# A change to a kernel

A Trainium2 kernel in raw Bass. Each change is traced through the code before it is run; then its result is given, and at the end why.

## The inputs

From the reference program:

~~~python
D_MODEL = 1024
BATCH = 1
SEQ = 1024
DEPTH = 2
GRID_W = 64
CTX_LEN = 256
CHUNK = 64
LN_EPS = 1e-5
GLA_WIDTH = D_MODEL // 2
GLA_HEADS = 4
GLA_DV = GLA_WIDTH // GLA_HEADS
GLA_DK = GLA_DV // 2
GLA_GATE_RANK = 16
GLA_GATE_NORM = 16.0
GLA_SIZES = (GLA_HEADS * GLA_DK, GLA_HEADS * GLA_DK, GLA_WIDTH, GLA_WIDTH, GLA_GATE_RANK, GLA_GATE_RANK)
GLA_COLS = sum(GLA_SIZES)
RWKV_WIDTH = D_MODEL // 2
RWKV_HEAD_DIM = 64
RWKV_HEADS = RWKV_WIDTH // RWKV_HEAD_DIM
RWKV_DECAY_RANK = 64
RWKV_ICLR_RANK = 64
RWKV_DECAY_SCALE = 0.6065306597
RWKV_GN_EPS = 64e-5
RWKV_SIZES = (RWKV_WIDTH, RWKV_WIDTH, RWKV_WIDTH, RWKV_WIDTH, RWKV_DECAY_RANK, RWKV_DECAY_RANK, RWKV_ICLR_RANK, RWKV_ICLR_RANK)
RWKV_COLS = sum(RWKV_SIZES)
EVEN_IN = GLA_COLS + RWKV_COLS
EVEN_OUT = GLA_WIDTH + RWKV_WIDTH
MLSTM_INNER = 2 * D_MODEL
MLSTM_HEADS = 4
MLSTM_DH = MLSTM_INNER // MLSTM_HEADS
QKV_BLOCK = 4
CONV_K = 3
kernel_name = 'hybrid_gla_rwkv7_mlstm_prefix_flow_block'
~~~

The reference program's inputs, by name, type and shape:

~~~text
x: float32 [1, 1024, 1024]
c: float32 [1, 1024]
ctx: float32 [1, 256, 1024]
c_ctx: float32 [1024]
mod_w: float32 [2, 1024, 3072]
mod_b: float32 [2, 3072]
ln_g: float32 [2, 1024]
ln_b: float32 [2, 1024]
e_w_in: float32 [1, 1024, 3872]
e_w_out: float32 [1, 1024, 1024]
gla_wa2_f: float32 [1, 16, 256]
gla_ba_f: float32 [1, 256]
gla_wa2_b: float32 [1, 16, 256]
gla_ba_b: float32 [1, 256]
gla_norm_g: float32 [1, 128]
rwkv_mu: float32 [1, 2304]
rwkv_w0_f: float32 [1, 512]
rwkv_ww2_f: float32 [1, 64, 512]
rwkv_w0_b: float32 [1, 512]
rwkv_ww2_b: float32 [1, 64, 512]
rwkv_a0_f: float32 [1, 512]
rwkv_wa2_f: float32 [1, 64, 512]
rwkv_a0_b: float32 [1, 512]
rwkv_wa2_b: float32 [1, 64, 512]
rwkv_k_k: float32 [1, 512]
rwkv_k_a: float32 [1, 512]
rwkv_r_k: float32 [1, 512]
rwkv_gn_g: float32 [1, 512]
rwkv_gn_b: float32 [1, 512]
o_w_in: float32 [1, 1024, 4096]
o_w_out: float32 [1, 2048, 1024]
ml_conv_w: float32 [1, 3, 3, 1, 2048]
ml_conv_b: float32 [1, 2048]
ml_wq: float32 [1, 512, 4, 4]
ml_wk: float32 [1, 512, 4, 4]
ml_wv: float32 [1, 512, 4, 4]
ml_wi_f: float32 [1, 6144, 4]
ml_bi_f: float32 [1, 4]
ml_wf_f: float32 [1, 6144, 4]
ml_bf_f: float32 [1, 4]
ml_wi_b: float32 [1, 6144, 4]
ml_bi_b: float32 [1, 4]
ml_wf_b: float32 [1, 6144, 4]
ml_bf_b: float32 [1, 4]
ml_norm_g: float32 [1, 2048]
ml_skip: float32 [1, 2048]
~~~

## The kernel

This version passes the check below. Parts that the changes do not touch are left out, as marked.

~~~python
from itertools import count as count_from
from contextlib import ExitStack, contextmanager
import numpy as np
import concourse.bass as bass
from concourse import mybir
F32 = mybir.dt.float32
F32R = mybir.dt.float32r
I32 = mybir.dt.int32
ALU = mybir.AluOpType
ACT = mybir.ActivationFunctionType
P = 128
D = 1024
# ... lines 13 to 23 left out
EPS_GN = 64e-5
# ... lines 25 to 85 left out
        self.eng, self.sem, self.n = eng, sem, 0
# ... lines 87 to 106 left out
V_GBA = V_MULR + 2
# ... lines 108 to 111 left out
GCOLS = 3 * D // GROUPS4
# ... lines 113 to 125 left out
def mod_columns(dve, G, bank, layer):
    src = G.PS[:, bank:bank + 2, :].rearrange("p a b -> p (a b)")[:, 0:GCOLS].rearrange("p (i g r) -> p g i r", g=GROUPS4, r=32)
# ... lines 128 to 138 left out
def front_phase(nc, A, G, xnat, hi, lo, w, wlr, win):
    with ExitStack() as ctx:
        def sb(n, s):
            return ctx.enter_context(nc.sbuf_tensor(n, s, F32))
# ... lines 143 to 145 left out
def front_program(nc, A, G, xnat, hi, lo, w, wlr, win, modw, modb, modrow, gates_sb, full, rows, c_rows, cols1):
# ... lines 147 to 153 left out
    sems = ("consts x_in c_in c_ps rows_in zeroed modb_in w0 w1 w2 w3 mod_k cols cols_sb cond_sb mod_ps mod_row vec_ps vec_sb gates_ps gate_row "
            "gate_ps gate_sb stored w_in small_in turned taken hi_ok lo_dve lo_pool")
    with phase(nc, sems) as (block, s):
# ... lines 157 to 163 left out
        def _(sp):
            def load(i):
                if i >= 4:
                    sp.wait_ge(s["mod_k"], i - 3)
                if i < KT:
                    sp.dma_start(ring[i % 4], A.mod_w[0, i * P:(i + 1) * P, 0:2 * D]).then_inc(ring_in[i % 4], 16)
                else:
                    k = 2 * (i - KT)
                    sp.dma_start(ring[i % 4].rearrange("p (k n) -> p k n", k=2),
                                 A.mod_w[0, k * P:(k + 2) * P, 2 * D:].rearrange("(k p) n -> p k n", p=P)).then_inc(ring_in[i % 4], 16)
            sp.dma_start(G.cst[:], A.consts[:, 0:G.ends[0]]).then_inc(s["consts"], 16)
            for i in range(KT):
                load(i)
            sp.dma_start(xnat[:, 0:CTXCH, :], A.ctx[0].rearrange("(c p) d -> p c d", p=P)).then_inc(s["x_in"], 16)
            sp.dma_start(xnat[:, CTXCH:NCH, :], A.x[0].rearrange("(c p) d -> p c d", p=P)).then_inc(s["x_in"], 16)
# ... lines 179 to 195 left out
        def _(pe):
# ... lines 197 to 214 left out
            pe.wait_ge(s["consts"], 16)
# ... lines 216 to 223 left out
            pe.wait_ge(s["x_in"], 32)
# ... lines 225 to 418 left out
def values_phase(nc, A, G, hi, lo, free, win, w, wh, wl, wvh, wvl, wlr):
# ... lines 420 to 424 left out
    sems = ("w_in0 w_in1 first_hi first_lo hi_ok lo_pool lr_ps lg_ok m_in0 m_in1 mod_k zeroed modb_in mod_row vec_ps vec_sb gate_ps gate_sb "
            "v_ps v_sb v_out0 v_out1 small step")
    with phase(nc, sems) as (block, s):
# ... lines 428 to 544 left out
def project_phase(nc, A, G, xnat, hi, lo, LW, LA):
    win = A.p["e_w_in"][0].rearrange("(k p) n -> p k n", p=P)
    with ExitStack() as ctx:
        def sb(n, s, t=F32):
            return ctx.enter_context(nc.sbuf_tensor(n, s, t))
# ... lines 550 to 556 left out
        with nc.sbuf_tensor("w_v_hi", [P, KT, 4 * P], F32R) as wvh, nc.sbuf_tensor("w_v_lo", [P, KT, 4 * P], F32R) as wvl:
# ... lines 558 to 586 left out
        sems = ("w_in0 w_in1 hi_ok lo_ok prod evicted mixed posted stored0 stored1 step consts lr_in k_in r_in v_in "
                "pp_ps by_act by_dve sq_ok c_ok ln_ok root e_ok pl_ok ready0 ready1 rk_ok kh_ok st0 st1 st_pl st_bonus pstep half_ok blk_st")
        with phase(nc, sems) as (block, s):
# ... lines 590 to 609 left out
            def _(sp):
# ... lines 611 to 613 left out
                def blocks_away(p, d):
                    sp.wait_ge(s["by_dve"], BY_DVE.index((f"blk{d}", p, 1)) + 1)
                    for i in range(2):
                        for k in range(4):
                            sp.dma_start(A.blk_d[2 * p + i, d, 10 * k:10 * k + 10].rearrange("b s t -> s b t"),
                                         blk[32 * k:32 * k + 32, 5 * i:5 * i + 5].rearrange("s c h t -> s (c h) t")).then_inc(s["blk_st"], 16)
# ... lines 620 to 625 left out
                def prep_io(n):
# ... lines 627 to 629 left out
                    if k == 1 and p:
                        blocks_away(p - 1, 1)
                    if k == 0:
                        if p == 0:
                            load_wab(0)
                        if p:
                            sp.wait_ge(s["kh_ok"], p)
                            sp.dma_start(K, A.v0_d[p - 1]).then_inc(s["v_in"], 16)
                            for i, (at, x) in enumerate(((S_AT, sg[1]), (S_BT, kk), (S_KT, kt[1]), (S_RT, rt[1]))):
# ... lines 639 to 644 stand in the diff
                            in_memory(sp, 2 + 4 * p)
                            sp.dma_start(K, A.k0_d[p]).then_inc(s["k_in"], 16)
                            in_memory(sp, 3 + 4 * p)
                            if p:
                                sp.wait_ge(s["rk_ok"], p)
                            sp.dma_start(R, A.r0_d[p]).then_inc(s["r_in"], 16)
# ... lines 651 to 658 left out
                sp.dma_start(G.cst_pair[:], A.consts[:, G.ends[2]:G.ends[3]]).then_inc(s["consts"], 16)
                for n in range(last + 1):
# ... lines 661 to 663 left out
                            sp.wait_ge(s["lo_ok"], n)
                        load_w(sp, n + 2, w_in[n % 2])
                    prep_io(n)
                    if n - 1 in STORED0:
                        made(sp, n - 1)
# ... lines 669 to 675 stand in the diff
                    sp.wait_ge(st[d], 4 * 64)
                sp.wait_ge(s["st_pl"], 64)
                sp.wait_ge(s["st_bonus"], 64)
                sp.wait_ge(s["blk_st"], 16 * 16 * 4)
            @block.tensor
            def _(pe):
# ... lines 682 to 713 left out
                for n in range(last + 1):
# ... lines 715 to 719 left out
                    for i in range(3):
# ... lines 721 to 723 left out
                        for name, p in PREP_PE.get((n, i), []):
                            if name == "w0":
                                pe.wait_ge(s["lr_in"], 64 * (p + 1))
                                if p == 0:
                                    pe.wait_ge(s["posted"], count(POSTED0, 0))
                                    pe.wait_ge(s["mixed"], 2)
                                    pe.wait_ge(s["consts"], 16)
# ... lines 731 to 743 left out
            def _(act):
# ... lines 745 to 754 left out
                def sigmoids(p, d):
                    if p:
                        act.wait_ge(st[d], 64 * p)
                    for name, dst, j in ((f"w{d}", sg[d], J_W0 + d), (f"a{d}", aa[d], J_A0 + d)):
                        for i in range(3):
# ... lines 760 to 762 left out
                            act.activation(dst[:, t], PS[:, bank, 0:m], ACT.Sigmoid, bias=col(p, j)).then_inc(s["by_act"], 1)
# ... lines 764 to 787 left out
                for n in range(last + 1):
# ... lines 789 to 793 left out
                    src = flat(PS, 3 * (n % 2))
                    if n in MIXED0:
# ... lines 796 to 798 left out
                        act.activation(raw[:, m % 2], src, ACT.Copy).then_inc(s["evicted"], 1)
                    else:
                        slot_free(act, n)
                        if kind == "gg":
                            act.activation(out(n), src, ACT.Silu).then_inc(s["evicted"], 1)
                        else:
                            act.activation(out(n), src, ACT.Copy, scale=0.125 if kind == "gq" else 1.0).then_inc(s["evicted"], 1)
# ... lines 806 to 921 left out
HC = NCH // 2
# ... lines 923 to 926 left out
def block32(k):
    return slice(32 * k, 32 * k + 32)
def rwkv_units(nc, A, G):
    with ExitStack() as ctx:
        def sb(n, s):
            return ctx.enter_context(nc.sbuf_tensor(n, s, F32))
# ... lines 933 to 936 left out
        G.cst_rwkv = sb("cst_rwkv", [P, G.ends[4] - G.ends[3]])
        U, Ut, tmp = sb("blocks", [P, 32, 32]), sb("blocks_t", [P, 32, 32]), sb("block_tmp", [P, 256])
        XQ, XE = sb("inv_first", [P, NCH, 64]), sb("inv_other", [P, NCH, 32])
        Y32, Y64 = sb("y32", [P, NCH, 32]), sb("y64", [P, NCH, 64])
        WU = [sb(f"wu{i}", [P, 4, P]) for i in range(2)]
        QT, GT, HS = sb("QT", [P, NCH, 2, P]), sb("GT", [P, NCH, 2, 64]), sb("HS", [P, NCH, 2, 64])
        Y, yc, sq = sb("Y_rwkv", [P, T]), sb("y_centered", [P, T]), sb("y_square", [P, T])
        S = sb("S_rwkv", [P, 2, NCH, 64])
        bonus, sG = sb("bonus_in", [P, T]), sb("sG_in", [P, T])
        PL, cols = sb("PL_all", [P, 4, 2, NCH]), sb("pair_cols_all", [P, 4, NPAIR])
# ... lines 947 to 953 stand in the diff
            return m // HC, m % NCH
        def half_chunks(n):
            return range(HC * n, HC * n + HC)
        def slots(n):
            return slice(HC * (n % 2), HC * (n % 2) + HC)
        def part(c, at, d=0, n=P):
            return C[:, c, at + P * d:at + P * d + n]
        def diag(d, n, k, j):
            return N[block32(k), 0, d, slots(n), :, block32(j)]
        def pieces(i):
            off, w = PIECES[i]
            return slice(off, off + w), w
        def out_bank(m):
# ... lines 967 to 972 stand in the diff
                    n, c = chunk(m)
# ... lines 974 to 984 stand in the diff
                def blocks_out(n):
                    def away(src, dst, sem):
                        for d in range(2):
                            sp.dma_start(dst[n, d].rearrange("b s t -> b (s t)"),
                                         src[64 * d:64 * d + 40].rearrange("b s t -> b (s t)")).then_inc(sem, 16)
                    sp.wait_ge(s["inv_ok"], n + 1)
                    away(U, A.inv_d, s["zu_st"])
                    sp.wait_ge(s["zt_ok"], n + 1)
                    away(Ut, A.invt_d, s["zt_st"])
                def blocks_back(n):
# ... lines 995 to 1016 stand in the diff
                def store(p):
                    sp.wait_ge(s["fin"], 3 * (p + 1))
                    sp.dma_start(A.yT_d[p + 4], yc[:]).then_inc(s["st"], 16)
                def gla_in():
                    sp.dma_start(G.lg[:], A.lg_d).then_inc(s["gla_in"], 16)
                    for d in range(2):
                        sp.dma_start(G.wa2[16 * d:16 * d + 16, :, 64 * d:64 * d + 64],
# ... lines 1024 to 1032 stand in the diff
                for m in half_chunks(1):
                    load(m)
                extras(0)
                blocks_out(0)
                blocks_in(1)
                blocks_back(0)
                sp.wait_ge(s["wa_zero"], 1)
                gla_in()
                for n in range(HALVES):
                    if n + 2 < HALVES:
                        for m in half_chunks(n + 2):
                            sp.wait_ge(s["out_dve"], m - NCH + 1)
                            load(m)
# ... lines 1046 to 1048 left out
                    if n + 1 < HALVES:
                        blocks_out(n + 1)
                        if n + 2 < HALVES:
                            blocks_in(n + 2)
# ... lines 1053 to 1057 left out
            def _(pe):
# ... lines 1059 to 1067 left out
                def bx(m):
                    n, c = chunk(m)
                    pe.wait_ge(ld[c], 32 * (m // NCH + 1))
                    if m % HC == 0 and n >= 2:
                        pe.wait_ge(s["wu_sb"], HC * (n - 1))
                    elif m:
                        pe.wait_ge(s["bx_sb"], m)
                    scores(m, S_BT, 0).then_inc(s["bx_ps"], 1)
                def kx(m):
                    n, c = chunk(m)
                    if m % HC == 0 and n >= 2:
                        pe.wait_ge(s["out_dve"], HC * (n - 1))
                        pe.wait_ge(s["out_act"], HC * (n - 1))
                    elif m:
                        pe.wait_ge(s["kx_sb"], m)
                    scores(m, S_KT, 2).then_inc(s["kx_ps"], 1)
                def nat(m):
                    n, c = chunk(m)
                    if m:
                        pe.wait_ge(s["nat_sb"], m)
# ... lines 1088 to 1091 left out
                    last.then_inc(s["nat_ps"], 1)
                def z(m):
                    n, c = chunk(m)
                    pe.wait_ge(s["kx_sb"], m + 1)
                    pe.wait_ge(s["nat_sb"], m + 1)
                    if m:
                        pe.wait_ge(s["z_sb"], m)
                    for d in range(2):
                        for h in range(2):
                            last = pe.matmul(PS[:, 6, (2 * d + h) * 64:(2 * d + h + 1) * 64], AR[m % 2][:, h, d, 0],
                                             part(c, S_V + 64 * h, 0, 64), start=True, stop=True)
                    last.then_inc(s["z_ps"], 1)
# ... lines 1104 to 1110 stand in the diff
                        pe.wait_ge(s["wu_sb"], HC * n)
                    for j in range(HC):
                        for h in range(2):
                            i = 2 * j + h
                            c = slots(n).start + j
                            for b in range(2):
                                for d in range(2):
                                    k1, k2 = PAIRED[d][b]
                                    first = XQ[block32(k1), i, 32 * (k1 % 2):32 * (k1 % 2) + 32] if b == d else XE[block32(k1), i]
                                    last = pe.matmul(PS[block32(k2), 0, 32 * i:32 * i + 32], N[block32(k1), 0, d, c, h, block32(k2)],
                                                     first, start=True, stop=True)
                    last.then_inc(s["y32_ps"], 1)
                def d32(n):
                    pe.wait_ge(s["y32_sb"], n + 1)
                    for j in range(HC):
                        for h in range(2):
                            i = 2 * j + h
                            c = slots(n).start + j
                            for d in range(2):
                                k1, k2 = PAIRED[d][d]
                                last = pe.matmul(PS[block32(k2), 1, 32 * i:32 * i + 32], N[block32(k2), 0, d, c, h, block32(k2)],
                                                 Y32[block32(k2), i], start=True, stop=True)
                    last.then_inc(s["d32_ps"], 1)
                def t32(n):
                    if n + 1 == HALVES:
                        pe.wait_ge(s["out_dve"], HC * n)
                        pe.wait_ge(s["out_act"], HC * n)
                    for j in range(HC):
                        for h in range(2):
                            i = 2 * j + h
                            c = slots(n).start + j
                            for b in range(2):
                                for d in range(2):
                                    k1, k2 = PAIRED[d][b]
                                    last = pe.matmul(PS[block32(k1), 2, 32 * i:32 * i + 32], Y32[block32(k2), i],
                                                     N[block32(k2), 0, d, c, h, block32(k2)], start=True, stop=True)
                    last.then_inc(s["t32_ps"], 1)
                def y64(n):
                    pe.wait_ge(s["d32_sb"], n + 1)
                    for j in range(HC):
                        for h in range(2):
                            i = 2 * j + h
                            c = slots(n).start + j
                            for d in range(2):
                                r1, r2 = HALVED[d]
                                last = pe.matmul(PS[r2, 3 + i // 8, 64 * (i % 8):64 * (i % 8) + 64], N[r1, 0, d, c, h, r2],
                                                 XQ[r1, i], start=True, stop=True)
                    last.then_inc(s["y64_ps"], 1)
                def t64(n):
                    pe.wait_ge(s["y64_sb"], n + 1)
                    pe.wait_ge(s["t32_sb"], n + 1)
                    if n + 1 < HALVES:
                        pe.wait_ge(s["z_sb"], HC * (n + 2))
                    for j in range(HC):
# ... lines 1165 to 1172 left out
                def wu(m):
                    n, c = chunk(m)
                    if m % HC == 0:
                        pe.wait_ge(s["t64_dve"], n + 1)
                        pe.wait_ge(s["t64_act"], n + 1)
                    elif m % HC >= 2:
# ... lines 1179 to 1186 left out
                def out(m):
                    n, c = chunk(m)
                    pe.wait_ge(s["wu_sb"], m + 1)
                    pe.wait_ge(s["rk_sb"], m + 1)
# ... lines 1191 to 1307 left out
            def _(act):
                def nat(m):
                    n, c = chunk(m)
                    act.wait_ge(s["nat_ps"], m + 1)
                    act.activation(C[:, c, S_BT:S_RT], PS[:, 4, :], ACT.Copy)
                    act.activation(C[:, c, S_AT:S_BT], PS[:, 5, 0:2 * P], ACT.Copy)
                    act.activation(part(c, S_V), PS[:, 5, 2 * P:3 * P], ACT.Copy).then_inc(s["nat_sb"], 1)
                def y32(n):
                    act.wait_ge(s["y32_ps"], n + 1)
                    act.activation(Y32[:].rearrange("p i n -> p (i n)"), PS[:, 0, 0:32 * NCH], ACT.Copy).then_inc(s["y32_sb"], 1)
                def t32(n):
                    act.wait_ge(s["t32_ps"], n + 1)
                    for d in range(2):
                        for k1, k2 in PAIRED[d]:
                            last = act.activation(diag(d, n, k1, k2), PS[block32(k1), 2, 0:32 * NCH].rearrange("p (c h n) -> p c h n", h=2, n=32),
# ... lines 1323 to 1329 left out
                def wu(m):
# ... lines 1331 to 1333 left out
                    act.activation(WU[m % 2][:].rearrange("p u n -> p (u n)"), PS[:, m % HC % 2, :], ACT.Copy).then_inc(s["wu_sb"], 1)
# ... lines 1335 to 1346 left out
                def root(p, i):
                    t, w = pieces(i)
                    act.wait_ge(s["vr_ps"], 3 * p + i + 1)
                    act.activation(sq[:, t], PS[:, 7, 0:w], ACT.Ln, scale=1.0 / 64, bias=eps[:]).then_inc(s["vr_sb"], 1)
                    if i == 2:
                        act.wait_ge(s["vr_sb"], 3 * (p + 1))
# ... lines 1353 to 1358 stand in the diff
                def use_stage(n):
                    p = (n - 2) // 2 if n % 2 == 0 and n else None
                    t32(n)
                    t64(n)
                    wu(HC * n)
                    for j, m in enumerate(half_chunks(n)):
                        if j + 1 < HC:
                            wu(m + 1)
                        out(m)
                        if p is not None and 1 <= j <= 3:
                            square(p, j - 1)
                        if p is not None and j >= 3:
# ... lines 1371 to 1378 stand in the diff
                    else:
                        y32(n)
                    use_stage(n)
                for i in range(3):
                    square(3, i)
                for i in range(3):
                    root(3, i)
# ... lines 1386 to 1397 stand in the diff
                        pool.wait_ge(s["zt_st"], 32 * n)
                    step.link(pool.memset(U[:].rearrange("b s t -> b (s t)")[0:104, 0:32 * 32:33], 1.0))
                    for k in range(30, 0, -1):
                        w = 31 - k
                        prod = tmp[0:104, 0:k * w].rearrange("b (i j) -> b i j", i=k)
                        step.link(pool.tensor_tensor(prod, U[0:104, 0:k, k:k + 1].broadcast_to([104, k, w]),
                                                     U[0:104, k:k + 1, k + 1:32].broadcast_to([104, k, w]), ALU.mult))
                        ins = pool.tensor_tensor(U[0:104, 0:k, k + 1:32], U[0:104, 0:k, k + 1:32], prod, ALU.add)
                        if k > 1:
                            step.link(ins)
                        else:
                            step.publish(ins, s["inv_ok"], n + 1)
                    pool.tensor_copy(Ut[0:104], U[0:104].rearrange("b s t -> b t s")).then_inc(s["zt_ok"], 1)
            @block.vector
            def _(dve):
                step = Steps(dve, s["step"])
                def bx(m):
                    n, c = chunk(m)
                    dve.wait_ge(s["bx_ps"], m + 1)
# ... lines 1417 to 1420 left out
                    last.then_inc(s["bx_sb"], 1)
                def kx(m):
                    dve.wait_ge(s["kx_ps"], m + 1)
                    if m >= 2:
                        dve.wait_ge(s["z_ps"], m - 1)
                    for h in range(2):
                        last = dve.tensor_tensor(AR[m % 2][:, h].rearrange("p a b c -> p (a b c)"), PS[:, 2 + h, :], G.c("score"), ALU.mult)
                    last.then_inc(s["kx_sb"], 1)
                def rk(m):
                    n, c = chunk(m)
                    dve.wait_ge(s["kx_sb"], m + 1)
                    dve.tensor_tensor(RK_[:, c], AR[m % 2][:, :, 0, 1], AR[m % 2][:, :, 1, 1], ALU.add).then_inc(s["rk_sb"], 1)
                def z(m):
                    n, c = chunk(m)
                    dve.wait_ge(s["z_ps"], m + 1)
                    dve.tensor_copy(C[:, c, S_Z:S_AT], PS[:, 6, 0:2 * P]).then_inc(s["z_sb"], 1)
                def d32(n):
                    dve.wait_ge(s["d32_ps"], n + 1)
                    for d in range(2):
                        k1, k2 = PAIRED[d][d]
                        last = dve.tensor_copy(XQ[block32(k2), :, 32 * (k1 % 2):32 * (k1 % 2) + 32],
                                               PS[block32(k2), 1, 0:32 * NCH].rearrange("p (i n) -> p i n", n=32))
                    last.then_inc(s["d32_sb"], 1)
                def y64(n):
                    dve.wait_ge(s["y64_ps"], n + 1)
# ... lines 1446 to 1461 left out
                def chain(p, i):
                    dve.wait_ge(s["ch_ps"], CHAIN * p + i + 1)
                    for d in range(2):
                        c, c1 = ORDER[d][i], ORDER[d][i + 1]
                        last = dve.scalar_tensor_tensor(S[:, d, c1], PS[:, 7, 64 * d:64 * d + 64], PL[:, p, d, c:c + 1], HS[:, c, d],
# ... lines 1467 to 1489 left out
                def score_stage(n):
                    p = (n - 3) // 2 if n % 2 and n >= 3 else None
                    for j, m in enumerate(half_chunks(n)):
# ... lines 1493 to 1501 left out
                    z(HC * n + HC - 1)
                def use_stage(n):
# ... lines 1504 to 1510 left out
                        readout(p, 1)
                        readout(p, 2)
                    for j, m in enumerate(half_chunks(n)):
                        out(m)
                        if p is not None and j < 3:
# ... lines 1516 to 1524 stand in the diff
                        score_stage(n + 1)
                    use_stage(n)
                for i in range(CHAIN):
                    chain(3, i)
                for i in range(3):
# ... lines 1530 to 1534 left out
GLA_HEADS = 4
# ... lines 1536 to 1538 left out
def gla_units(nc, A, G):
    with ExitStack() as ctx:
        def sb(n, s):
            return ctx.enter_context(nc.sbuf_tensor(n, s, F32))
        wa2, lg, ba = G.wa2, G.lg, G.vc[:, V_GBA:V_GBA + GLA_HEADS]
# ... lines 1544 to 1548 left out
        KN, S = sb("gla_KN", [P, NCH, P]), sb("S_gla", [P, NCH, P])
# ... lines 1550 to 1553 left out
        eps = sb("eps_gla", [P, 1])
# ... lines 1555 to 1557 left out
        sems = ("zero s_zero eps_ok lgr_ok st_in0 st_in1 nat_in gv_in0 gv_in1 x_ps x_sb gate_ok log_ok sum_ok turned qd_ex kd_ex qd_ok kd_ok base_ps base_sb "
# ... lines 1559 to 1580 left out
        with phase(nc, sems) as (block, s):
# ... lines 1582 to 1584 left out
            def _(sp):
                def load_st(h):
                    for dst, src in ((q, A.gq_d), (k, A.gk_d)):
                        sp.dma_start(dst[0:64, h % 2], src[h // 2][rows(h % 2)]).then_inc(st_in[h % 2], 16)
# ... lines 1589 to 1621 left out
            def _(pe):
                def gates(h):
# ... lines 1624 to 1626 left out
                    for i, (off, m) in enumerate(PIECES):
# ... lines 1628 to 1632 left out
                        pe.matmul(PS[rows(1), prep_bank(i), 0:m], wa2[:, h, rows(1)], lgr[:, off:off + m], start=True, stop=True).then_inc(s["x_ps"], 1)
# ... lines 1634 to 1715 left out
                def readout(h):
                    if h == 0:
                        pe.wait_ge(s["zero"], 4)
                        pe.wait_ge(s["s_zero"], 1)
# ... lines 1720 to 1764 left out
            def _(act):
# ... lines 1766 to 1808 left out
                def far(h):
                    act.wait_ge(s["scored"], NLEV * h + 1)
                    if h == 0:
                        act.wait_ge(s["zero"], 2)
# ... lines 1813 to 1835 left out
                def root(h):
                    act.wait_ge(s["var_ps"], h + 1)
                    act.activation(sq[:], flat(PS, 3), ACT.Ln, scale=1.0 / P, bias=eps[:]).then_inc(s["ln_ok"], 1)
# ... lines 1839 to 1877 left out
            def _(pool):
                def backward(h):
# ... lines 1880 to 1883 left out
                    if h == 1:
                        pool.wait_ge(s["zero"], 4)
                    elif h:
                        pool.wait_ge(s["blk_sb"], 8 * (h - 1))
                    for j, dst in enumerate((q, k)):
                        for i, (lo, hi) in enumerate(TURNED):
                            if h or j or i:
                                pool.wait_ge(s["turned"], 4 * h + 2 * j + i)
                            pool.tensor_copy(dst[rows(1), h % 2, lo:hi], nat[rows(1), j, lo:hi][:, ::-1]).then_inc(s["turned"], 1)
# ... lines 1893 to 1904 left out
                pool.memset(AT[:, 0].rearrange("p d c t -> p (d c t)"), 0.0).then_inc(s["zero"], 1)
                pool.wait_ge(s["zero"], 1)
                pool.memset(AT[:, 1].rearrange("p d c t -> p (d c t)"), 0.0).then_inc(s["zero"], 1)
                pool.wait_ge(s["zero"], 2)
                pool.memset(qd[rows(1), :, 0], 0.0).then_inc(s["zero"], 1)
                pool.wait_ge(s["zero"], 3)
                pool.memset(qd[rows(0), :, 1], 0.0).then_inc(s["zero"], 1)
# ... lines 1912 to 1916 left out
            def _(dve):
# ... lines 1918 to 1994 left out
                dve.memset(eps[:], EPS_LN).then_inc(s["eps_ok"], 1)
                dve.memset(S[:, 0], 0.0).then_inc(s["s_zero"], 1)
# ... lines 1997 to 2030 left out
def out0_phase(nc, A, G, w_out, x_of, xnew, extra):
    with ExitStack() as ctx:
        def sb(n, s, t=F32):
            return ctx.enter_context(nc.sbuf_tensor(f"{n}0", s, t))
# ... lines 2035 to 2043 left out
        eps = sb("eps_ln", [P, 1])
# ... lines 2045 to 2047 left out
        sems = ("y_in0 y_in1 y_in2 y_in3 t_in0 t_in1 w_in0 w_in1 wh_ok wl_ok yh_ok yl_ok th_ok tl_ok row_in x_in0 x_in1 x_in2 used tile_used "
                "taken summed mean_ok root added stored step eps_ok extra_in")
        FIRST = 4
        with phase(nc, sems) as (block, s):
            w_in, t_in = [s["w_in0"], s["w_in1"]], [s["t_in0"], s["t_in1"]]
            y_in, x_in = [s[f"y_in{i}"] for i in range(4)], [s["x_in0"], s["x_in1"], s["x_in2"]]
# ... lines 2054 to 2059 left out
            def _(sp):
# ... lines 2061 to 2074 left out
                def finish(n):
                    sp.wait_ge(s["added"], n + 1)
                    sp.dma_start(A.x1_d[n], xnew[:, n]).then_inc(s["stored"], 16)
                    if n + 3 < NCH:
                        sp.wait_ge(s["summed"], n + 1)
                        sp.dma_start(x[:, n % 3], x_of(n + 3)).then_inc(x_in[n % 3], 16)
                for k in range(KT):
# ... lines 2082 to 2086 left out
                    if k == 3:
# ... lines 2088 to 2090 left out
                        for n in range(3):
                            sp.dma_start(x[:, n], x_of(n)).then_inc(x_in[n], 16)
# ... lines 2093 to 2132 left out
            def _(dve):
# ... lines 2134 to 2141 left out
                def norm(n):
                    i, rn = n % 2, r[:, n % 4]
                    dve.wait_ge(s["taken"], n + 1)
                    dve.wait_ge(x_in[n % 3], 16 * (n // 3 + 1))
# ... lines 2146 to 2154 left out
                dve.memset(eps[:], EPS_LN).then_inc(s["eps_ok"], 1)
# ... lines 2156 to 2170 left out
            def _(act):
# ... lines 2172 to 2175 left out
                def root(n):
# ... lines 2177 to 2179 left out
                    act.activation(rstd[:, n % 2, 0:1], mv[:, n % 2, 1:2], ACT.Sqrt, bias=eps[:]).then_inc(s["root"], 1)
# ... lines 2181 to 2212 left out
def out_phase(nc, A, G, layer, yT_d, w_out, n_k, tiles, x_of, xnew, store, extra=None):
    with ExitStack() as ctx:
        def sb(n, s, t=F32):
            return ctx.enter_context(nc.sbuf_tensor(f"{n}{layer}", s, t))
# ... lines 2217 to 2226 left out
        eps = sb("eps_ln", [P, 1])
# ... lines 2228 to 2230 left out
        sems = ("y_in0 y_in1 y_in2 w_in0 w_in1 wh_ok wl_ok yh_ok yl_ok yl_late row_in x_in0 x_in1 x_in2 used taken summed mean_ok root added "
# ... lines 2232 to 2236 left out
        with phase(nc, sems) as (block, s):
            stored, w_in = [s["stored0"], s["stored1"]], [s["w_in0"], s["w_in1"]]
            y_in, x_in = [s["y_in0"], s["y_in1"], s["y_in2"]], [s["x_in0"], s["x_in1"], s["x_in2"]]
# ... lines 2240 to 2250 left out
            def _(sp):
# ... lines 2252 to 2258 left out
                def finish(n):
                    sp.wait_ge(s["added"], n + 1)
                    sp.dma_start(store(tiles[n]), xnew[:, n % ring]).then_inc(stored[n % 2], 16)
                    if n + 3 < len(tiles):
                        sp.wait_ge(s["summed"], n + 1)
                        sp.dma_start(x[:, n % 3], x_of(tiles[n + 3])).then_inc(x_in[n % 3], 16)
                for g in range(len(groups)):
                    for k in range(n_k):
# ... lines 2267 to 2272 left out
                        if g == 0 and k == 3:
# ... lines 2274 to 2276 left out
                            for n in range(3):
                                sp.dma_start(x[:, n], x_of(tiles[n])).then_inc(x_in[n], 16)
# ... lines 2279 to 2310 left out
            def _(dve):
# ... lines 2312 to 2322 left out
                def norm(n):
                    i, rn = n % 2, r[:, n % 4]
                    dve.wait_ge(s["taken"], n + 1)
                    dve.wait_ge(x_in[n % 3], 16 * (n // 3 + 1))
# ... lines 2327 to 2337 left out
                dve.memset(eps[:], EPS_LN).then_inc(s["eps_ok"], 1)
# ... lines 2339 to 2350 left out
            def _(act):
# ... lines 2352 to 2362 left out
                def root(n):
# ... lines 2364 to 2366 left out
                    act.activation(rstd[:, n % 2, 0:1], mv[:, n % 2, 1:2], ACT.Sqrt, bias=eps[:]).then_inc(s["root"], 1)
# ... lines 2368 to 2392 left out
def mlstm_inputs(nc, A, G, B):
    TILES = NT1
    with ExitStack() as ctx:
        def sb(n, s, t=F32):
            return ctx.enter_context(nc.sbuf_tensor(n, s, t))
# ... lines 2398 to 2417 left out
        def high_part(eng, i, src=None):
            return eng.activation(wh[i][:], w[:, i] if src is None else src, ACT.Copy)
        def low_part(eng, i, src=None):
# ... lines 2421 to 2429 left out
        sems = ("zero w_in0 w_in1 hi_ok lo_ok bd_ok bdt_ps bdt_sb fold_ps fold_sb bqk_sb xm_ps xm_sb padded "
                "z_ps z_sb conv_ok xc_ok kh_ok kl_ok q_ps qh_ok ql_ok v_ps v_sb gate_ps gate_sb step z_st v_st0 v_st1 x_st0 x_st1 k_st q_st bias_in")
        with phase(nc, sems) as (block, s):
            w_in, v_st, x_st = [s["w_in0"], s["w_in1"]], [s["v_st0"], s["v_st1"]], [s["x_st0"], s["x_st1"]]
            @block.sync
            def _(sp):
                load_w(sp, 1, w_in[1])
                for t in range(TILES):
# ... lines 2438 to 2442 left out
                    sp.wait_ge(s["z_sb"], t + 1)
# ... lines 2444 to 2456 left out
                    if t == 0:
                        sp.wait_ge(s["zero"], 1)
# ... lines 2459 to 2468 left out
            def _(pe):
# ... lines 2470 to 2489 left out
                def z_part(t):
# ... lines 2491 to 2495 left out
                    last.then_inc(s["z_ps"], 1)
# ... lines 2497 to 2506 left out
                def q_part(t):
# ... lines 2508 to 2510 left out
                    pe.wait_ge(s["z_sb"], t + 1)
# ... lines 2512 to 2541 left out
            def _(act):
                def high(t):
                    act.wait_ge(w_in[t % 2], 32 * ((t + 1) // 2))
                    if t >= 2:
                        act.wait_ge(s["z_ps"], t - 1)
                        act.wait_ge(s["lo_ok"], t - 1)
                    high_part(act, t % 2).then_inc(s["hi_ok"], 1)
                def x_out(t):
# ... lines 2550 to 2553 left out
                    else:
                        act.wait_ge(s["zero"], 1)
# ... lines 2556 to 2565 left out
                for t in range(TILES):
# ... lines 2567 to 2569 left out
                    act.wait_ge(s["z_ps"], t + 1)
                    if t:
                        act.wait_ge(s["z_st"], 16 * t)
                    act.activation(sz, flat(PS, 3)[:, 0:SEQ], ACT.Silu).then_inc(s["z_sb"], 1)
# ... lines 2574 to 2601 left out
            def _(pool):
                for t in range(TILES):
                    if t + 1 < TILES:
                        pool.wait_ge(s["hi_ok"], t + 1)
                        if t:
                            pool.wait_ge(s["z_ps"], t)
# ... lines 2608 to 2615 left out
            def _(dve):
# ... lines 2617 to 2639 left out
                dve.memset(padl[:].rearrange("p a b -> p (a b)"), 0.0).then_inc(s["zero"], 1)
                dve.wait_ge(s["zero"], 1)
# ... lines 2642 to 2678 left out
def mlstm_heads(nc, A, G, B):
# ... lines 2680 to 2687 left out
    with ExitStack() as ctx:
        def sb(n, s, t=F32):
            return ctx.enter_context(nc.sbuf_tensor(n, s, t))
# ... lines 2691 to 2705 left out
        eps, bias = sb("eps_h", [P, 1]), B.bias
# ... lines 2707 to 2712 left out
        sems = ("zero x_ok l_ok a_ok ga_ok rows_ok gturned cols_ok m_st pcol_in floor_ok gstep gact_step "
                "row_in k_in0 k_in1 k_in2 k_in3 k_in4 q_in0 q_in1 v_in x_in z_in v_hi v_lo w_hi w_lo scored weighted even_done d_ok diag_ok av_ps av_sb mean_ok root normed "
                "turned skip_ok y_half y_ok step stored")
        with phase(nc, sems) as (block, s):
# ... lines 2717 to 2726 left out
            def _(sp):
                def load_k(h, g):
# ... lines 2729 to 2731 left out
                    for dst, src in ((KH, B.kh_d), (KL, B.kl_d)):
                        sp.dma_start(dst[:, :, t].bitcast(F32), src[h * 4:h * 4 + 4, :, t].rearrange("k p t -> p k t")).then_inc(k_in[g], 16)
# ... lines 2734 to 2946 left out
            def _(dve):
                step = Steps(dve, s["step"])
                gstep = Steps(dve, s["gstep"])
                def gates():
                    low, back = slice(0, 64), slice(64, 128)
# ... lines 2952 to 2976 left out
                def gate_columns():
                    for j, first in ((0, 0), (1, CTXCH)):
                        dve.wait_ge(s["gturned"], j + 1)
                        src = PS[:, 2 * j:2 * j + 2, 0:NCH * HEADS1].rearrange("p d (c h) -> p d c h", h=HEADS1)
# ... lines 2981 to 2996 left out
                def weigh(m, g, a):
# ... lines 2998 to 3001 left out
                    src = PS[:, 4 + x % 4, :].rearrange("p (j a t) -> p j a t", j=2, a=2)
# ... lines 3003 to 3099 left out
def build(nc, inputs, out):
    A = Names()
    A.p = inputs
    A.x, A.ctx, A.mod_w, A.consts = inputs["x"], inputs["ctx"], inputs["mod_w"], inputs["consts"]
    def scratch(name, shape):
        return nc.dram_tensor(name, shape, F32, kind="Internal").ap()
    A.gates_d = scratch("gates_d", (3, P, D))
    A.cols0_d = scratch("cols0_d", (4, P, NPAIR))
    A.cols1_d = scratch("cols1_d", (NT1, P, TILE_PARAMS))
    A.lg_d = scratch("lg_d", (32, T))
    A.yT_d = scratch("yT_d", (KT, P, T))
    A.x1_d = scratch("x1_d", (NCH, P, D))
    A.r0_d, A.k0_d, A.v0_d, A.g0_d = (scratch(n, (4, P, T)) for n in ("r0_d", "k0_d", "v0_d", "g0_d"))
    A.gq_d, A.gk_d, A.gg_d = scratch("gq_d", (2, P, T)), scratch("gk_d", (2, P, T)), scratch("gg_d", (4, P, T))
    A.blk_d, A.inv_d, A.invt_d = (scratch(n, (HALVES, 2, 40, 32, 32)) for n in ("blk_d", "inv_d", "invt_d"))
    A.in_d, A.pl_d, A.bonus_d = scratch("in_d", (4, NCH, P, S_V - S_AT)), scratch("pl_d", (4, P, 2 * NCH)), scratch("bonus_d", (4, P, T))
    A.gv_d = scratch("gv_d", (P, NCH, 4 * P))
    at, ends = const_layout()
    with ExitStack() as ctx:
        def sb(n, s):
            return ctx.enter_context(nc.sbuf_tensor(n, s, F32))
        G = Names()
        G.count = 0
        G.PS = ctx.enter_context(nc.psum_tensor("PS", [P, 8, 512], F32))
        G.ends = ends
        G.cst = sb("cst", [P, ends[0]])
# ... lines 3126 to 3136 left out
        G.c = const
        G.vc = sb("vc", [P, P])
        G.modc = sb("modc", [P, 2, 16, 2])
        with ExitStack() as early:
            G.cst_pair = early.enter_context(nc.sbuf_tensor("cst_pair", [P, G.ends[3] - G.ends[2]], F32))
            with nc.sbuf_tensor("LW", [P, T], F32) as LW, nc.sbuf_tensor("LA", [P, T], F32) as LA:
                with nc.sbuf_tensor("cond", [P, KT, 32], F32) as G.cond, nc.sbuf_tensor("xnat", [P, NCH, D], F32) as xnat:
                    with nc.sbuf_tensor("h0_hi", [P, KT, T], F32R) as hi, nc.sbuf_tensor("h0_lo", [P, KT, T], F32R) as lo:
                        project_phase(nc, A, G, xnat, hi, lo, LW, LA)
            G.cst0 = early.enter_context(nc.sbuf_tensor("cst0_gla", [P, G.ends[2] - G.ends[1]], F32))
            G.wa2 = early.enter_context(nc.sbuf_tensor("wa2", [32, GLA_HEADS, P], F32))
            G.lg = early.enter_context(nc.sbuf_tensor("lg", [32, T], F32))
            rwkv_units(nc, A, G)
            gla_units(nc, A, G)
        B = Names()
        G.cst_late = sb("cst_late", [P, G.ends[1] - G.ends[0]])
        B.gates, B.bias = sb("gates1", [P, LRT]), sb("gate_bias", [P, 1])
        with ExitStack() as c1:
            B.cols, B.wqkv, B.wg = (c1.enter_context(nc.sbuf_tensor(n, [P, NT1] + x, F32))
# ... lines 3156 to 3177 left out
        with nc.sbuf_tensor("xlast", [P, 2, D], F32) as xlast:
# ... lines 3179 to 3216 left out
~~~

## The check

Each version is built for the chip and then run in the instruction-level simulator with its race detector on. The run must end, and the outputs must be finite and agree with the reference within bounds. A version can fail by a data race, a semaphore race, a deadlock, NaN or inf, wrong values, a read of memory that it has not written, or a refusal by the build. The simulator fills memory that was never written with NaN and refuses most reads of bytes that still belong to an earlier tile.

## Change 1, to the kernel above

~~~diff
--- before.py
+++ after.py
@@ -639,6 +639,8 @@
                                 sp.wait_ge(ready[1], 4 * p - 3 + i)
                                 put(p - 1, 1, at, x)
                             blocks_away(p - 1, 0)
+                            if p == 4:
+                                blocks_away(3, 1)
                             sp.wait_ge(s["by_dve"], BY_DVE.index(("bonus", p - 1, 2)) + 1)
                             sp.dma_start(A.bonus_d[p - 1], khs).then_inc(s["st_bonus"], 16)
                         if p < 4:
@@ -669,7 +671,6 @@
                         sp.dma_start(dest(n - 1), out(n - 1)).then_inc(stored[STORED0.index(n - 1) % OUTS0], 16)
                 made(sp, last)
                 sp.dma_start(dest(last), out(last)).then_inc(stored[STORED0.index(last) % OUTS0], 16)
-                blocks_away(3, 1)
                 for i in range(OUTS0):
                     sp.wait_ge(stored[i], 16 * len(range(i, len(STORED0), OUTS0)))
                 for d in range(2):
@@ -947,7 +948,7 @@
         eps = sb("eps_gn", [P, 1])
         PS = G.PS
         loads = " ".join(f"ld{c}" for c in range(NCH))
-        sems = (loads + " consts once zero bx_ps bx_sb kx_ps kx_sb rk_sb nat_ps nat_sb z_ps z_sb rel_in inv_ok zt_ok zu_st zt_st x_in y32_ps y32_sb "
+        sems = (loads + " consts once zero u_zero s_zero bx_ps bx_sb kx_ps kx_sb rk_sb nat_ps nat_sb z_ps z_sb rel_in inv_ok zt_ok zu_st zt_st x_in y32_ps y32_sb "
                 "d32_ps d32_sb t32_ps t32_sb y64_ps y64_sb t64_ps t64_dve t64_act wu_ps wu_sb out_ps out_dve out_act "
                 "ch_ps ch_sb rd_ps rd_sb mn_ps mn_sb sq_ok vr_ps vr_sb rt_ok fin st gb_in wa_zero gla_in step inv_step")
         def chunk(m):
@@ -967,6 +968,17 @@
             return 2 + 2 * (m % HC % 2)
         with phase(nc, sems) as (block, s):
             ld = [s[f"ld{c}"] for c in range(NCH)]
+            def firsts_back(eng, n):
+                def back(dst, src, k):
+                    eng.dma_start(dst, src[10 * k:10 * k + 10].rearrange("b s t -> s b t")).then_inc(s["x_in"], 16)
+                for k in (2, 3):
+                    back(XQ[block32(k), :, 32 * (k - 2):32 * (k - 2) + 32], A.inv_d[n, 1], k)
+                back(XE[block32(1)], A.inv_d[n, 1], 1)
+                if n == 0:
+                    eng.wait_ge(s["zt_st"], 32)
+                for k in (0, 1):
+                    back(XQ[block32(k), :, 32 * k:32 * k + 32], A.invt_d[n, 0], k)
+                back(XE[block32(2)], A.invt_d[n, 0], 2)
             @block.sync
             def _(sp):
                 def load(m):
@@ -974,11 +986,8 @@
                     sp.dma_start(C[:, c, S_AT:S_V], A.in_d[n // 2, c]).then_inc(ld[c], 16)
                     sp.dma_start(C[:, c, S_V:S_ALL], A.v0_d[n // 2][:, c * CH:c * CH + CH]).then_inc(ld[c], 16)
                 def blocks_in(n):
-                    if n:
-                        sp.wait_ge(s["zt_ok"], n)
-                        sp.wait_ge(s["zu_st"], 32 * n)
-                    else:
-                        sp.wait_ge(s["zero"], 1)
+                    sp.wait_ge(s["zt_ok"], n)
+                    sp.wait_ge(s["zu_st"], 32 * n)
                     for d in range(2):
                         sp.dma_start(U[64 * d:64 * d + 40].rearrange("b s t -> b (s t)"),
                                      A.blk_d[n, d].rearrange("b s t -> b (s t)")).then_inc(s["rel_in"], 16)
@@ -995,22 +1004,16 @@
                     def back(dst, src, k):
                         sp.dma_start(dst, src[10 * k:10 * k + 10].rearrange("b s t -> s b t")).then_inc(s["x_in"], 16)
                     sp.wait_ge(s["bx_sb"], HC * (n + 1))
-                    if n:
-                        sp.wait_ge(s["y64_ps"], n)
-                    else:
-                        sp.wait_ge(s["zero"], 4)
                     sp.wait_ge(s["zu_st"], 32 * (n + 1))
-                    for k in (2, 3):
-                        back(XQ[block32(k), :, 32 * (k - 2):32 * (k - 2) + 32], A.inv_d[n, 1], k)
-                    back(XE[block32(1)], A.inv_d[n, 1], 1)
                     for k in range(4):
                         back(diag(0, n, k, k).rearrange("s c h t -> s (c h) t"), A.inv_d[n, 0], k)
                     sp.wait_ge(s["zt_st"], 32 * (n + 1))
-                    for k in (0, 1):
-                        back(XQ[block32(k), :, 32 * k:32 * k + 32], A.invt_d[n, 0], k)
-                    back(XE[block32(2)], A.invt_d[n, 0], 2)
                     for k in range(4):
                         back(diag(1, n, k, k).rearrange("s c h t -> s (c h) t"), A.invt_d[n, 1], k)
+                    if n == 0:
+                        return
+                    sp.wait_ge(s["y64_ps"], n)
+                    firsts_back(sp, n)
                 def extras(p):
                     sp.dma_start(bonus[:], A.bonus_d[p]).then_inc(s["gb_in"], 16)
                     sp.dma_start(sG[:], A.g0_d[p]).then_inc(s["gb_in"], 16)
@@ -1024,9 +1027,7 @@
                                      A.p["gla_wa2_" + "fb"[d]][0].rearrange("r (h c) -> r h c", c=64)).then_inc(s["gla_in"], 16)
                     sp.dma_start(G.cst0[:], A.consts[:, G.ends[1]:G.ends[2]]).then_inc(s["gla_in"], 16)
                 sp.dma_start(G.cst_rwkv[:], A.consts[:, G.ends[3]:G.ends[4]]).then_inc(s["consts"], 16)
-                load(0)
-                blocks_in(0)
-                for m in half_chunks(0)[1:]:
+                for m in half_chunks(0):
                     load(m)
                 sp.dma_start(PL[:].rearrange("p a d c -> p a (d c)"), A.pl_d.rearrange("a p n -> p a n")).then_inc(s["once"], 16)
                 sp.dma_start(cols[:], A.cols0_d.rearrange("a p j -> p a j")).then_inc(s["once"], 16)
@@ -1104,7 +1105,7 @@
                 def y32(n):
                     pe.wait_ge(s["x_in"], 224 * (n + 1))
                     if n == 0:
-                        pe.wait_ge(s["zero"], 4)
+                        pe.wait_ge(s["zero"], 1)
                     if n + 1 < HALVES:
                         pe.wait_ge(s["bx_sb"], HC * (n + 2))
                     else:
@@ -1353,6 +1354,10 @@
                         act.activation(sq[:], sq[:], ACT.Exp, scale=-0.5).then_inc(s["rt_ok"], 1)
                 def score_stage(n):
                     for j, m in enumerate(half_chunks(n)):
+                        if j == HC - 1 and n == 1:
+                            act.wait_ge(s["zero"], 1)
+                            act.wait_ge(s["zu_st"], 32)
+                            firsts_back(act, 0)
                         if j == HC - 1 and n:
                             y32(n - 1)
                         nat(m)
@@ -1371,8 +1376,11 @@
                             root(p, j - 3)
                     if p is not None:
                         root(p, 2)
+                act.wait_ge(s["u_zero"], 1)
+                for d in range(2):
+                    act.dma_start(U[64 * d:64 * d + 40].rearrange("b s t -> b (s t)"), A.blk_d[0, d].rearrange("b s t -> b (s t)")).then_inc(s["rel_in"], 16)
                 score_stage(0)
-                act.wait_ge(s["zero"], 4)
+                act.wait_ge(s["s_zero"], 2)
                 for n in range(HALVES):
                     if n + 1 < HALVES:
                         score_stage(n + 1)
@@ -1386,12 +1394,8 @@
             @block.gpsimd
             def _(pool):
                 step = Steps(pool, s["inv_step"])
-                pool.memset(U[:], 0.0).then_inc(s["zero"], 1)
                 pool.memset(XQ[:], 0.0).then_inc(s["zero"], 1)
-                pool.memset(eps[:], EPS_GN).then_inc(s["zero"], 1)
-                pool.memset(S[:], 0.0).then_inc(s["zero"], 1)
-                pool.memset(G.wa2[:], 0.0).then_inc(s["wa_zero"], 1)
-                pool.wait_ge(s["zero"], 4)
+                pool.wait_ge(s["zero"], 1)
                 for n in range(HALVES):
                     pool.wait_ge(s["rel_in"], 32 * (n + 1))
                     if n:
@@ -1516,9 +1520,13 @@
                             mean(p, j)
                         if n % 2 and n >= 3 and j < 3:
                             final((n - 3) // 2, j)
+                dve.memset(U[:], 0.0).then_inc(s["u_zero"], 1)
+                dve.memset(eps[:], EPS_GN).then_inc(s["s_zero"], 1)
+                dve.memset(S[:], 0.0).then_inc(s["s_zero"], 1)
+                dve.memset(G.wa2[:], 0.0).then_inc(s["wa_zero"], 1)
                 dve.wait_ge(s["consts"], 16)
                 score_stage(0)
-                dve.wait_ge(s["zero"], 4)
+                dve.wait_ge(s["s_zero"], 2)
                 dve.wait_ge(s["once"], 32)
                 for n in range(HALVES):
                     if n + 1 < HALVES:
~~~

### Trace

1. Hunks in order.
 - Project phase: the call `blocks_away(3, 1)` moves from the tail into `prep_io`, at k = 0, p = 4. It touches `blk`, `A.blk_d`, `by_dve` and `blk_st`.
 - `sems` gains `u_zero` and `s_zero`.
 - New `firsts_back(eng, n)`: six DMAs into XQ and XE on `x_in`, with a `zt_st` wait for n = 0.
 - `blocks_in` loses its n = 0 branch (`zero` >= 1).
 - `blocks_back`: the wait on `y64_ps` moves from before all loads to after the eight diag loads. The `zero` >= 4 wait goes, and n = 0 returns before the XQ/XE loads.
 - SP prologue: `blocks_in(0)` goes.
 - PE `y32`: `zero` 4 becomes 1.
 - ACT: it issues `firsts_back(act, 0)` in score_stage(1), issues the two U loads of half 0 on `rel_in`, and waits on `s_zero` >= 2.
 - Pool: only the XQ memset remains.
 - DVE: it now does the memsets of U, eps, S and `G.wa2`.

2. Project phase. Each `blocks_away` issues 2*4 = 8 DMAs of 16, so 128, and eight calls give 1024, equal to `16 * 16 * 4`. The order (3,0) then (3,1) is kept. Could the earlier wait on `by_dve` for ("blk1", 3, 1) block SP before `dest(n - 1)` is stored, with DVE depending on that store? BY_DVE and the DVE program are left out, so this stays an open risk and no finding.

3. U for half 0. DVE `memset(U)` increments `u_zero`. ACT waits `u_zero` >= 1 and issues two DMAs, 32 on `rel_in`. Pool waits `rel_in` >= 32, then reads rows 0:104. Rows 40 to 63 hold the zeros, ordered through `u_zero`, ACT, then `rel_in`. Could half 1's loads fill Pool's count of 32? `blocks_in(1)` waits `zt_ok` >= 1, which Pool posts only after passing that wait. This is ordered. A plain copy from the ACT queue is a legal HWDGE transfer.

4. S, eps and wa2. ACT waits `s_zero` >= 2 before any root reads eps. DVE waits `s_zero` >= 2 before `chain` writes S. SP waits `wa_zero` >= 1 before loading wa2. PE no longer has `zero` >= 4 before it reads S. Its `y32(0)` wait `bx_sb` >= 10 names increments of DVE operations placed after the S memset on DVE's strict FIFO, whose next operation starts after the pipeline drains. That covers the later reads of S on PE.

5. XQ and XE for half 0. Pool's memset gives `zero` = 1 and ACT waits `zero` >= 1 before writing. ACT waits `zu_st` >= 32 for `inv_d`, then `zt_st` >= 32 for `invt_d`. SP issues those stores without needing ACT's later work: `blocks_out(0)` needs only `inv_ok` and `zt_ok`. `blocks_back(0)` needs `bx_sb` >= 5, from score stage 0. No cycle appears there.

6. Counting `x_in`. Diag loads are 4 + 4 = 8 and first loads are 2+1+2+1 = 6, so 14*16 = 224 per half. PE `y32(n)` waits `224 * (n + 1)`. For half 0, SP gives 128 and ACT gives 96. The threshold is exact only if no load of half n+1 can increment before `y32(n)` has passed its wait. The old code had `sp.wait_ge(s["y64_ps"], n)` before every load of `blocks_back(n)` with n >= 1, and y64(n-1) follows y32(n-1) on PE. Now the eight diag loads, worth 128, precede that wait. What else holds them back?

7. First trip, `blocks_back(1)`. In the SP loop at n = 0, `for m in half_chunks(n + 2)` waits `out_dve` >= m - 10 + 1, that is 1 to 5. Outputs of half 0 need `wu_sb`, which needs `t64_dve`, behind y32(0) on PE. So `x_in` >= 224 was already met by its own increments before batch 1 starts. This is ordered.

8. Middle trip, n = 3: m = 20+5 to 29 gives waits `out_dve` >= 16 to 20, so half 3 is out and y32(3) passed 896 before batch 4 is issued. The same holds up to n = 5, whose waits are 26 to 30, before batch 6.

9. Last trip, n = 6. `if n + 2 < HALVES` is false with HALVES = 8 (4 pairs, two halves each), so there is no `out_dve` wait. SP passes `blocks_out(7)`: `inv_ok` >= 8 and `zt_ok` >= 8, both from Pool. Pool needs `rel_in` >= 256, whose last load was issued around n = 5. Then `blocks_back(7)` waits `bx_sb` >= 40 and `zu_st` >= 256. Does `bx_sb` >= 40 imply y32(6) has passed? `y32(6)` itself waits `x_in` >= 224*7 = 1568 and then `bx_sb` >= 5*8 = 40. PE must therefore have issued bx(39) earlier, and 40 can be reached while PE still stands at the 1568 wait. Nothing links `inv_ok`, `zu_st` or `zt_st` of half 7 to the completion of batch 6's loads.

10. Consequence: before y32(6), batches 0 to 5 give 1344. Batch 6 should supply 224. Batch 7's diag loads can now supply up to 128 of it while `firsts_back(sp, 6)` or diag loads of half 6 are still in flight. The Trainium skill's DMA page says completion is not FIFO per issuing engine and warns of this very fill when transfers in flight share a semaphore. So the wait for 1568 can be met by different increments, and y32(6) could read XQ or XE blocks not yet landed.

11. Could the left-out lines 1046 to 1048 or 1053 to 1057 close this? The call of `blocks_back(n + 1)` stands among the latter. A store's `fin` wait possible at n = 6 would come from use_stage(5), which precedes score_stage(7) and y32(6), so it would not order anything here. A wait belonging to half 6 itself would, but none is printed.

12. Weighing. The zero semaphores and the ACT-issued loads close. The project-phase move is unresolved. The exposed fault is the shared `x_in` count once `y64_ps` stands after the diag loads of half 7, where no `out_dve` wait covers for it. Timing may rarely produce stale data, since Pool's inversion is long, but the ordering is missing on every schedule. The race detector should report a semaphore race on `x_in`.

Verdict before the run: it fails with a semaphore race (chance of passing: 17 in 100).

### Result

The version failed with a semaphore race.

~~~text
SemaphoreRace: SP (I-5690) increments semaphore 220:x_in_3 from 1568 to 1584 and is not ordered after PE (I-9106)'s wait for it >= 1568, which can be met by SP (I-5666) (incremented it to 1360), SP (I-5667) (incremented it to 1376), SP (I-5668) (incremented it to 1392), SP (I-5669) (incremented it to 1408), SP (I-5671) (incremented it to 1424), SP (I-5672) (incremented it to 1440), SP (I-5673) (incremented it to 1456), SP (I-5674) (incremented it to 1472), SP (I-5676) (incremented it to 1488), SP (I-5677) (incremented it to 1504), SP (I-5678) (incremented it to 1520), SP (I-5679) (incremented it to 1536), SP (I-5680) (incremented it to 1552), SP (I-5681) (incremented it to 1568) and also by SP (I-5667) (incremented it to 1376), SP (I-5668) (incremented it to 1392), SP (I-5669) (incremented it to 1408), SP (I-5671) (incremented it to 1424), SP (I-5672) (incremented it to 1440), SP (I-5673
~~~

## Trying a fix

Steps 9 and 10 found it: the fourteen listed `SP` increments, 1360 to 1568, are batch 6, and I-5690 is the first diag load of `blocks_back(7)`, unordered after the 1568 wait of `y32(6)`. The repair must order those loads after it; `y32_ps` does, leaving `y64_ps` later.

~~~diff
--- before.py
+++ after.py
@@ -1005,4 +1005,6 @@
                         sp.dma_start(dst, src[10 * k:10 * k + 10].rearrange("b s t -> s b t")).then_inc(s["x_in"], 16)
                     sp.wait_ge(s["bx_sb"], HC * (n + 1))
+                    if n:
+                        sp.wait_ge(s["y32_ps"], n)
                     sp.wait_ge(s["zu_st"], 32 * (n + 1))
                     for k in range(4):
~~~

The last matmul of `y32(n - 1)` raises `y32_ps` to n after that function's `x_in` wait, so every diag increment of batch n follows it. No deadlock appears: `y32(6)` needs batch 6 and the loads of half 7, both issued before `blocks_back(7)`, and the earlier kernel waited there for the later `y64_ps`. No semaphore is added. The remaining risk is a second race among the moved memsets or loads, hidden behind this one. Chance of passing: 86 in 100.

The patched version passed the check.

The pass confirms that the reported `x_in` race is gone and that the wait on `y32_ps` deadlocks nothing, though the patched version was not run on a chip. It cures the fault: batch n now follows the threshold wait of `y32(n - 1)`. The diag loads stay ahead of the `y64_ps` wait. What is given up is any start of half 7's diag loads before `y32(6)` has finished. The try's "must order those loads after it" is too strict: an order after batch 6's own increments, which the wait counted, would also have served. The hidden race that the forecast feared did not show.

## Why change 1 failed

A wait for at least a count is safe from an uncounted increment that is ordered after the wait, or after the increments that the wait counted. This rule for the check decides the case.

Before the change, `sp.wait_ge(s["y64_ps"], n)` stood ahead of every `x_in` load of a later half, and so kept those loads behind the wait of `y32(n - 1)`.

The Trainium skill's DMA page reports stale data when transfers in flight share a semaphore, so a chip could read unlanded XQ, XE or N blocks; not run.

The trace in hindsight. The verdict was right, by the real cause: steps 9 and 10 decided it, and the run confirms the pair.

Recounted: 1024 on `blk_st`, 224, 896, 1344 and 1568 on `x_in`, and the `out_dve` waits 1 to 5, 16 to 20 and 26 to 30 all hold.

Step 4 is false in its reason: "whose next operation starts after the pipeline drains". The Trainium skill's vector page says the DRAIN is no data-visibility fence. What orders S for PE is the `bx_sb` count that it awaits in `y32(0)`: those increments stand on DVE operations placed after the S memset.

Step 6 is too strict in "The threshold is exact only if": a load that may increment before the wait has passed is still safe when it is ordered after the increments that the wait counted.

Steps 2 and 11 rested on left-out lines. The result settles step 11, since nothing there ordered half 7. Step 2's doubt is not in the message, and the patched version keeps that move and passes.

To carry over. When a wait is moved below some loads that share a counting semaphore, check on every loop trip, and with most care on the last, where guarded waits vanish, that each of those loads is ordered after the consumer's earlier wait or after the increments that this wait counted.
